# A change to a kernel

A Trainium2 kernel in raw Bass. Each change is traced through the code before it is run; then its result is given, and at the end why.

## The inputs

From the reference program:

~~~python
D_MODEL = 1024
BATCH = 1
SEQ = 256
DEPTH = 2
CONV_WIDTH = D_MODEL // 2
CONV_K = 3
N_HEADS = 8
QK_NOPE_DIM = 64
QK_ROPE_DIM = 32
V_HEAD_DIM = 64
QK_HEAD_DIM = QK_NOPE_DIM + QK_ROPE_DIM
Q_LORA_RANK = 256
KV_LORA_RANK = 128
ROPE_THETA = 10000.0
Q_BLOCK = 128
N_BRANCHES = 2
IN_COLS = 3 * CONV_WIDTH + Q_LORA_RANK + KV_LORA_RANK + QK_ROPE_DIM + N_BRANCHES * D_MODEL
N_EXPERTS = 16
N_GROUPS = 4
EXPERTS_PER_GROUP = N_EXPERTS // N_GROUPS
TOP_K = 2
D_EXPERT = 256
D_SHARED = 256
EPS = 1e-6
kernel_name = "hybrid_conv_mla_grouped_moe_adaln_encoder"
_drawn_inputs = setup_inputs
def setup_inputs(seed: int = 0) -> dict:
    key = jax.random.key(seed)
    ks = jax.random.split(key, 32)
    f32 = jnp.float32
    def nrm(k, shape, fan_in, mult=1.0):
        return jax.random.normal(k, shape, f32) * (mult * fan_in ** -0.5)
    def gain(k, shape):
        return 1.0 + 0.02 * jax.random.normal(k, shape, f32)
    x = jax.random.normal(ks[0], (BATCH, SEQ, D_MODEL), f32)
    c = jax.random.normal(ks[1], (BATCH, D_MODEL), f32)
    offset = jax.random.randint(ks[2], (BATCH, 1), 0, SEQ, dtype=jnp.int32)
    positions = jnp.broadcast_to(jnp.arange(SEQ, dtype=jnp.int32)[None, :], (BATCH, SEQ)) + offset
    L = DEPTH
    return {
        'x': x,
        'c': c,
        'positions': positions,
        'w_ada': nrm(ks[3], (L, D_MODEL, 6 * D_MODEL), D_MODEL, 0.5),
        'b_ada': 0.01 * jax.random.normal(ks[4], (L, 6 * D_MODEL), f32),
        'g_mix': gain(ks[5], (L, D_MODEL)),
        'g_ffn': gain(ks[6], (L, D_MODEL)),
        'w_in': nrm(ks[7], (L, D_MODEL, IN_COLS), D_MODEL),
        'conv_w': nrm(ks[8], (L, CONV_K, CONV_WIDTH), CONV_K),
        'g_q_a': gain(ks[9], (L, Q_LORA_RANK)),
        'w_uq': nrm(ks[10], (L, Q_LORA_RANK, N_HEADS * QK_HEAD_DIM), Q_LORA_RANK),
        'g_kv_a': gain(ks[11], (L, KV_LORA_RANK)),
        'w_ukv': nrm(ks[12], (L, KV_LORA_RANK, N_HEADS * (QK_NOPE_DIM + V_HEAD_DIM)), KV_LORA_RANK),
        'g_qn': gain(ks[13], (L, QK_HEAD_DIM)),
        'g_kn': gain(ks[14], (L, QK_HEAD_DIM)),
        'w_conv_out': nrm(ks[15], (L, CONV_WIDTH, D_MODEL), CONV_WIDTH),
        'w_attn_out': nrm(ks[16], (L, N_HEADS * V_HEAD_DIM, D_MODEL), N_HEADS * V_HEAD_DIM),
        'w_o': nrm(ks[17], (L, D_MODEL, D_MODEL), D_MODEL),
        'w_router': nrm(ks[18], (D_MODEL, N_EXPERTS), D_MODEL),
        'b_router': 0.01 * jax.random.normal(ks[19], (N_EXPERTS,), f32),
        'w_e_gate': nrm(ks[20], (L, N_EXPERTS, D_MODEL, D_EXPERT), D_MODEL),
        'w_e_up': nrm(ks[21], (L, N_EXPERTS, D_MODEL, D_EXPERT), D_MODEL),
        'w_e_down': nrm(ks[22], (L, N_EXPERTS, D_EXPERT, D_MODEL), D_EXPERT),
        'w_s_gate': nrm(ks[23], (L, D_MODEL, D_SHARED), D_MODEL),
        'w_s_up': nrm(ks[24], (L, D_MODEL, D_SHARED), D_MODEL),
        'w_s_down': nrm(ks[25], (L, D_SHARED, D_MODEL), D_SHARED),
    }
def setup_inputs(seed=0):
    import zlib
    import numpy as np
    out = dict(_drawn_inputs(seed))
    spreads = {}
    factors = {'g_q_a': 8.0, 'g_kv_a': 5.121, 'g_qn': 8.0, 'g_kn': 8.0}
    for name, (base, spread) in spreads.items():
        noise = np.random.default_rng([zlib.crc32(name.encode()), seed]).standard_normal(out[name].shape)
        drawn = base * np.exp(spread * noise) if base else spread * noise
        out[name] = __import__('jax').numpy.asarray(drawn.astype(out[name].dtype))
    for name, factor in factors.items():
        out[name] = (out[name] * factor).astype(out[name].dtype)
    return out
~~~

## The kernel

This version passes the check below. Parts that the changes do not touch are left out, as marked.

~~~python
from contextlib import ExitStack
import numpy as np
import concourse.bass as bass
from concourse import mybir
from concourse.alu_op_type import AluOpType as ALU
ACT = mybir.ActivationFunctionType
AX = mybir.AxisListType
F32 = mybir.dt.float32
BF16 = mybir.dt.bfloat16
I32 = mybir.dt.int32
F32R = mybir.dt.float32r
P = 128
EPS = 1e-6
ROPE_THETA = 10000.0
BANK = 512
SLOTS = 64
HIGH_BITS = -4096
CHUNK = 4096
RING = 5
class Signal:
    def __init__(self, sem, per_layer=1):
        self.sem, self.per_layer = sem, per_layer
    def __call__(self, layer, n=1):
        return self.sem, layer * self.per_layer + n
def trunk(nc, x, c, positions, w_ada, b_ada, g_mix, g_ffn, w_in, conv_w, g_q_a, w_uq, g_kv_a, w_ukv,
          g_qn, g_kn, w_conv_out, w_attn_out, w_o, w_router, b_router, w_e_gate, w_e_up, w_e_down,
          w_s_gate, w_s_up, w_s_down, out):
    _, S, D = x.shape
    L = w_in.shape[0]
    CW = w_conv_out.shape[1]
    QR, KR = w_uq.shape[1], w_ukv.shape[1]
    E, F = w_e_gate.shape[1], w_e_gate.shape[3]
    DH = g_qn.shape[1]
    NH = w_uq.shape[2] // DH
    VD = w_attn_out.shape[1] // NH
    ND = w_ukv.shape[2] // NH - VD
    RD = DH - ND
    HALF = RD // 2
    GRP = 4
    EPG = E // GRP
    T = S // P
    C = D // P
    NB = CW // P
    LAT = QR + KR + RD
    QB = QR // P
    PAIRS = E // 2
    GROUPS = S // SLOTS
    EXTRAS = 8
    assert 2 * S // SLOTS <= EXTRAS
    ITERS = EXTRAS // 2
    SCALE = DH ** -0.5
    FC = F // P
    UNITS = 22
    F_LOADED = 6 * 16
# ... lines 55 to 59 left out
    with ExitStack() as ctx:
        def sb(name, shape, dt=F32):
            return ctx.enter_context(nc.sbuf_tensor(name, shape, dt))
        def signal(name, per_layer=1):
            return Signal(ctx.enter_context(nc.semaphore(name)), per_layer)
# ... lines 65 to 73 left out
        ada_bias = sb("ada_bias", [P, 2, BANK])
        mod_cols = sb("mod_cols", [P, 2, 3, 2 * C])
        gain = sb("gain", [P, 2, 2, C])
        ident = sb("ident", [P, P])
        tri = sb("tri", [P, P], BF16)
        ones = sb("ones", [P, P], BF16)
        slot_id = sb("slot_id", [P, SLOTS])
        count_up = sb("count_up", [P, E + 1])
        lower = sb("lower", [P, GRP, EPG])
        b_router_sb = sb("b_router_sb", [P, E])
        head_gain = sb("head_gain", [P, L, 2, DH])
        NPRM = 2 * C + QB + 1 + 3 * NB
        cols = sb("cols", [P, L * NPRM])
        c_act = sb("c_act", [P, C, 32])
# ... lines 88 to 115 left out
        def over(name, start, shape):
            nc.sbuf_base = start
            t = nc.alloc_sbuf_tensor(name, shape, F32R)
            nc.sbuf_base = work_end
            return t
        def work_address(a):
            return work_end - 4 * (17928 - a)
        def part(a, *shape):
            n = int(np.prod(shape))
            names = "abcd"[:len(shape)]
            v = work[:, a:a + n]
            if len(shape) == 1:
                return v
            return v.rearrange(f"p ({' '.join(names)}) -> p {' '.join(names)}",
                               **{k: s for k, s in zip(names, shape)})
        xn = part(0, T, D)
        merged = part(0, C, S)
        cc_tmp = part(2048, 2, BANK)
        u = part(3072, NB, S + 2)
        yc = part(4104, NB, S)
        qk = part(5128, T, 2, NH, DH)
        sq = part(8200, 2 * NH, DH)
        lat_n = part(8200, T, QR + KR)
        v_sb = part(9736, T, NH, VD)
        qkT = part(10760, 2, 2, S)
        tanh_b = part(11784, C, S)
        oT = part(13832, NH // 2, S)
        probs = part(14856, 2, T, S)
        rot_tmp = part(14856, 4, 2 * NH, HALF)
        probsT = part(15880, 2, T, S)
# ... lines 146 to 168 left out
        NF = E * (GROUPS - 1)
        LEAD = 32
# ... lines 171 to 180 left out
        psum = ctx.enter_context(nc.psum_tensor("psum", [P, 8, BANK], F32))
# ... lines 182 to 190 left out
        consts = signal("consts_ready")
# ... lines 192 to 194 left out
        c_tanh = signal("c_tanh_ready")
        c_ready = signal("c_act_ready")
        angles_ready = signal("angles_ready")
        rope_ready = signal("cos_sin_ready")
        dve = signal("vector_step_done")
        pool = signal("pool_step_done")
        ada_sums = signal("ada_sums")
        ada_row_ready = signal("ada_row_ready")
        ada_turned = signal("ada_turned")
        mod_ready = signal("mod_columns_ready")
        gate_ready = signal("gate_row_ready", 2)
        gain_ready = signal("gain_ready", 2)
        x_squares = signal("x_squares_ready", 2)
# ... lines 208 to 222 left out
        unit_psum = signal("unit_in_psum", UNITS)
# ... lines 224 to 296 left out
        chunks, number = [], {}
        def chunk(key, pieces, freed_by):
            number[key] = len(chunks)
            chunks.append((pieces, freed_by))
        def ada_chunks(s, parts=range(4)):
            w = w_ada[s // 3, :, (s % 3) * 4 * BANK:(s % 3 + 1) * 4 * BANK].rearrange("(c p) n -> p c n", p=P)
            for i in parts:
                chunk(("ada", s, i), [(2, 0, 0, w[:, 2 * i:2 * i + 2, :])], ada_sums(0, 4 * s + i + 1))
        def in_chunk(l, key, a, n, freed_by):
            chunk((key, l), [(C, 0, 0, w_in[l, :, a:a + n].rearrange("(c p) n -> p c n", p=P))], freed_by)
        ada_chunks(0)
        for l in range(L):
            in_chunk(l, "lat", o_lat, LAT, lat_psum(l, T))
            in_chunk(l, "cc", o_cc, CW, unit_psum(l, 3))
# ... lines 311 to 340 left out
            for k in range(3):
                chunk(("extra", l, k), [], moe_psum(l))
        def slot(key, k):
            return ring[:, number[key] % RING, :].rearrange("p (k n) -> p k n", k=k)
        def loaded(key):
            n = number[key]
            return slot_loaded[n % RING].sem, 16 * len(pieces_before(n))
        def pieces_before(n):
            return [q for i in range(n % RING, n + 1, RING) for q in chunks[i][0]]
        PRM = {}
# ... lines 351 to 355 left out
        NROWS = at
        def col(name, l, i, n=1):
            return cols[:, PRM[name, l] + i:PRM[name, l] + i + n]
# ... lines 359 to 362 left out
        def _(sp):
            sp.wait_ge(c_loaded.sem, 16)
            def load_pair(l, j):
                slots = [ring[:, number["extra", l, k] % RING, :] for k in range(3)]
                for k in range(2):
                    e = sp.value_load(extra_expert[0:1, bass.ds(2 * j + k, 1)], min_val=0, max_val=E - 1)
                    dst = slots[k].rearrange("p (c n) -> p c n", c=C)
                    for at, w in ((0, w_e_gate), (F, w_e_up)):
                        sp.dma_start(dst[:, :, at:at + F], w[l, bass.ds(e, 1)].rearrange("e (c p) n -> p (e c) n", p=P)) \
                            .then_inc(x_loaded_w.sem, 16)
                    dst = slots[2].rearrange("p (k n) -> p k n", k=2 * FC)
                    sp.dma_start(dst[:, k * FC:(k + 1) * FC, :],
                                 w_e_down[l, bass.ds(e, 1)].rearrange("e (c p) n -> p (e c) n", p=P)) \
                        .then_inc(x_loaded_w.sem, 16)
            def load_first_extras(l):
                for k in range(3):
                    sp.wait_ge(*chunks[number["extra", l, k] - RING][1])
                sp.wait_ge(*extras_ready(l))
                listed = sp.value_load(n_extras[0:1, 0:1], min_val=0, max_val=EXTRAS)
                with sp.If(listed > 0):
                    load_pair(l, 0)
                return listed
            def load_further_extras(l, listed):
                before = sp.value_load(passes_before[0:1, 0:1], min_val=0, max_val=L * ITERS)
                with sp.Fori(1, ITERS) as j:
                    with sp.If(listed > 2 * j):
                        sp.wait_ge(x_free.sem, j + before + 1)
                        load_pair(l, j)
            for n, (pieces, _) in enumerate(chunks):
                for l in range(L):
                    if n == number["extra", l, 0]:
                        listed = load_first_extras(l)
                    if n == number["extra", l, 2] + RING - 2:
                        load_further_extras(l, listed)
                if n >= RING and pieces:
                    sp.wait_ge(*chunks[n - RING][1])
                for rows, a, at, src in pieces:
                    width = src.shape[2]
                    dst = ring[:, n % RING, :].rearrange("p (k n) -> p k n", k=rows)[:, a:a + src.shape[1], at:at + width]
                    sp.dma_start(dst, src).then_inc(slot_loaded[n % RING].sem, 16)
                if n == 0:
                    sp.dma_start(x_sb[:, :, :], x[0].rearrange("(t p) d -> p t d", p=P)).then_inc(x_loaded.sem, 16)
                if n == 1:
                    sp.wait_ge(params_loaded.sem, 16 * (9 + T))
                for l in range(L):
                    if n == number["cc", l]:
                        if l:
                            sp.wait_ge(*up_psum(l - 1, 2 * T))
                        sp.dma_start(uq_sb, w_uq[l].rearrange("(c p) n -> p c n", p=P)).then_inc(latw_loaded.sem, 16)
                        sp.dma_start(ukv_sb, w_ukv[l]).then_inc(latw_loaded.sem, 16)
                    if n == number["shared", l]:
                        if l:
                            sp.wait_ge(*s_down_psum(l - 1))
                        sp.dma_start(sdown_sb[:, :, :], w_s_down[l].rearrange("(c p) n -> p c n", p=P)) \
                            .then_inc(sdown_loaded.sem, 16)
            load_further_extras(L - 1, listed)
            sp.wait_ge(*moe_added(L - 1))
            sp.dma_start(out[0].rearrange("(t p) d -> p t d", p=P), x_sb[:, :, :]).then_inc(out_stored.sem, 16)
            sp.wait_ge(out_stored.sem, 16)
        @block.gpsimd
        def _(gp):
            step = [0]
            def link(ins):
                step[0] += 1
                ins.then_inc(pool.sem, 1)
                gp.wait_ge(pool.sem, step[0])
            link(gp.memset(ident[:, :], 0.0))
            gp.affine_select(out=ident[:, :], in_=ident[:, :], compare_op=ALU.not_equal, fill=1.0, base=0,
                             pattern=[[-1, P]], channel_multiplier=1).then_inc(consts.sem, 1)
            link(gp.memset(tri[:, :], 1.0))
            gp.affine_select(out=tri[:, :], in_=tri[:, :], compare_op=ALU.is_gt, fill=0.0, base=0,
                             pattern=[[1, P]], channel_multiplier=-1).then_inc(consts.sem, 1)
            gp.memset(ones[:, :], 1.0).then_inc(consts.sem, 1)
            gp.iota(ids_i, pattern=[[1, SLOTS]], base=-2 * S, channel_multiplier=0).then_inc(consts.sem, 1)
            gp.iota(count_i, pattern=[[1, E + 1]], base=0, channel_multiplier=0).then_inc(consts.sem, 1)
            gp.memset(minus_half[:, :], -0.5).then_inc(consts.sem, 1)
            gp.wait_ge(*consts(0, 6))
            def power(l, n, width):
                gp.wait_ge(*ms_ready(l, n))
                gp.tensor_tensor(rstd[:, 0:width], mean_sq[:, 0:width], minus_half[:, 0:width], ALU.pow) \
                    .then_inc(rstd_ready.sem, 1)
                gp.wait_ge(*rstd_ready(l, n))
            def gates(l, which):
                gp.wait_ge(*ada_row_ready(0, 3 * l + 2 + which))
                if l:
                    gp.wait_ge(*(mix_added if which == 0 else moe_added)(l - 1))
                first = 0 if which == 0 else 2
                for j in range(2):
                    q = 32 * (first + j)
                    ins = gp.partition_broadcast(gate_rows[:, which, j * BANK:(j + 1) * BANK], ada_row[q:q + 1, :], P)
                    if j == 0:
                        link(ins)
                ins.then_inc(gate_ready.sem, 1)
                gp.wait_ge(*gate_ready(l, which + 1))
            for l in range(L):
                power(l, 1, T)
                power(l, 2, 2 * T)
                power(l, 3, 2 * NH)
                power(l, 4, 2 * NH)
                gates(l, 0)
                gates(l, 1)
                power(l, 5, T)
        @block.scalar
        def _(act):
            def load_bias(s):
                if s >= 2:
                    act.wait_ge(*ada_row_ready(0, s - 1))
                for j in range(4):
                    a = ((s % 3) * 4 + j) * BANK
                    act.dma_start(ada_bias[32 * j:32 * j + 32, s % 2, :],
                                  b_ada[s // 3, a:a + BANK].partition_broadcast(32)) \
                        .then_inc(bias_loaded[s % 2].sem, 16)
# ... lines 475 to 494 left out
            def mod_columns(s, bank):
                act.wait_ge(*ada_turned(0, s + 1))
                src = psum[:, bank, :].rearrange("p (b j r) -> p j b r", b=4, r=32)[:, :, :, 0]
                nc.scalar.activation(mod_cols[:, (s // 3) % 2, s % 3, :].rearrange("p (j b) -> p j b", b=4), src,
                                     ACT.Identity).then_inc(mod_ready.sem, 1)
                if s + 2 < 3 * L:
                    load_bias(s + 2)
            def square_x(l, which):
                if which:
                    act.wait_ge(*mix_added(l))
                elif l:
                    act.wait_ge(*moe_added(l - 1))
                else:
                    act.wait_ge(x_loaded.sem, 16)
                for t in range(T):
                    ins = nc.scalar.activation(xn[:, t, :], x_sb[:, t, :], ACT.Square, accum_out=sumsq[:, t, 0:1])
                ins.then_inc(x_squares.sem, 1)
            def modulate_half(l, which):
                act.wait_ge(*gain_ready(l, which + 1))
                for b in range(2):
                    act.wait_ge(*xnT_ready(l, 4 * which + b + 1))
                    for k in range(2):
                        q = 2 * b + k
                        ins = nc.scalar.activation(hT[:, q, :], psum[:, 3 + b, k * S:(k + 1) * S], ACT.Identity,
                                                   bias=sh_of(l, which)[:, q:q + 1],
                                                   scale=gain[:, l % 2, which, q:q + 1])
                ins.then_inc(hT_act.sem, 1)
# ... lines 522 to 526 left out
            for l in range(L):
# ... lines 528 to 536 left out
                def copy_cc(j):
                    act.wait_ge(*unit_psum(l, 2 * j + 1))
                    nc.scalar.activation(cc_tmp[:, j, :], psum[:, 0, :], ACT.Identity).then_inc(cc_ready.sem, 1)
# ... lines 540 to 560 left out
                def square_qk(t):
                    act.wait_ge(*qkv_copied(l, 2 * t + 2))
                    act.wait_ge(*lat_ready(l, t + 1))
                    if t:
                        act.wait_ge(*ms_ready(l, 3))
                    nc.scalar.activation(sq[:, :, :], qk[:, t].rearrange("p a h d -> p (a h) d"), ACT.Square) \
                        .then_inc(qk_squares.sem, 1)
                def copy_ya(j):
                    act.wait_ge(*unit_psum(l, 7 + j))
                    nc.scalar.activation(merged[:, 2 * j:2 * j + 2, :].rearrange("p c s -> p (c s)"),
                                         psum[:, j % 2, :], ACT.Identity, scale=0.5).then_inc(ya_ready.sem, 1)
                def tanh_unit(n):
                    act.wait_ge(*unit_psum(l, n + 1))
                    if n < 14:
                        j = n - 10
                        if j >= 2:
                            act.wait_ge(*ga_used(l, j - 1))
                        nc.scalar.activation(tanh_a[:, j % 2, :], psum[:, n % 2, :], ACT.Tanh, scale=0.5) \
                            .then_inc(ga_tanh.sem, 1)
                    else:
                        j = n - 14
                        nc.scalar.activation(tanh_b[:, 2 * j:2 * j + 2, :].rearrange("p c s -> p (c s)"),
                                             psum[:, n % 2, :], ACT.Tanh, scale=0.5).then_inc(gb_tanh.sem, 1)
# ... lines 584 to 590 left out
                def copy_qkT(h):
                    act.wait_ge(*qkT_psum(l, h + 1))
                    if h >= 2:
                        act.wait_ge(*scores_psum(l, h - 1))
                    nc.scalar.activation(qkT[0:DH, h % 2].rearrange("p a s -> p (a s)"), psum[0:DH, 2, :],
                                         ACT.Identity).then_inc(qkT_ready.sem, 1)
                copy_qkT(0)
                for h in range(NH):
# ... lines 599 to 604 left out
                        ins = nc.scalar.activation(probs[:, h % 2, t, :], psum[:, 4 + h % 2, t * S:(t + 1) * S], ACT.Exp,
                                                   bias=bias_m[:, h % 2, t:t + 1], scale=SCALE,
                                                   accum_out=denom[:, h % 2, t:t + 1])
                    ins.then_inc(exp_done.sem, 1)
                    if h < 7:
                        tanh_unit(11 + h)
                    if h == 4:
                        mod_columns(3 * l + 1, 3)
                    act.wait_ge(*pT_psum(l, h + 1))
                    if h >= 2:
                        act.wait_ge(*pv_psum(l, h - 1))
                    nc.scalar.activation(probsT[:, h % 2].rearrange("p a s -> p (a s)"), psum[:, 6, :],
                                         ACT.Identity).then_inc(pT_ready.sem, 1)
                mod_columns(3 * l + 2, 3)
                square_x(l, 1)
                modulate_half(l, 1)
                if l + 1 < L:
                    mod_columns(3 * l + 3, 7)
                act.wait_ge(*router_psum(l))
                nc.scalar.activation(router_out[0:E, :], psum[0:E, 5, 0:S], ACT.Identity).then_inc(router_copied.sem, 1)
# ... lines 625 to 643 left out
                def copy_y(i):
                    act.wait_ge(*down_psum(l, 2 * i + 1))
                    nc.scalar.activation(y[:, 0:BANK], psum[:, 7, :], ACT.Identity).then_inc(y_act.sem, 1)
# ... lines 647 to 679 left out
        def _(ve):
            step = [0]
            def link(ins):
                step[0] += 1
                ins.then_inc(dve.sem, 1)
                ve.wait_ge(dve.sem, step[0])
            for i in range(HALF):
                nc.vector.memset(freq[:, i:i + 1], float(np.float32(ROPE_THETA ** (-i / HALF))))
            nc.vector.memset(passes_f[:, :], 0.0)
            link(nc.vector.memset(lower[:, :, :], 0.0))
            for i in range(1, GRP):
                ins = nc.vector.memset(lower[:, i, 0:i], 1.0)
            link(ins)
            ve.wait_ge(*consts(0, 6))
            nc.vector.tensor_copy(slot_id[:, :], ids_i)
            link(nc.vector.tensor_copy(count_up[:, :], count_i))
            ve.wait_ge(*c_tanh(0))
            link(nc.vector.scalar_tensor_tensor(out=c_tmp[:, 1, :], in0=c_tmp[:, 0, :], scalar=1.0,
                                                in1=psum[:, 5, 0:C], op0=ALU.add, op1=ALU.mult))
            nc.vector.tensor_scalar(c_act[:, :, :], c_tmp[:, 1, :].unsqueeze(2).broadcast_to([P, C, 32]), 0.5, None,
# ... lines 700 to 722 left out
            def mean_squares(l, n, outs):
                for k, (dst, src, width) in enumerate(outs):
                    ins = nc.vector.tensor_scalar(dst, src, 1.0 / width, EPS, ALU.mult, ALU.add)
                ins.then_inc(ms_ready.sem, 1)
                ve.wait_ge(*rstd_ready(l, n))
            def norm_x(l, which):
                ve.wait_ge(*x_squares(l, which + 1))
                mean_squares(l, 5 if which else 1, [(mean_sq[:, 0:T], sumsq[:, :, 0], D)])
                for t in range(T):
                    ins = nc.vector.tensor_scalar(xn[:, t, :], x_sb[:, t, :], rstd[:, t:t + 1], None, ALU.mult)
                ins.then_inc(xn_ready.sem, 1)
            def add_bias(s, bank):
                ve.wait_ge(*ada_sums(0, 4 * s + 4))
                ve.wait_ge(bias_loaded[s % 2].sem, 64 * (s // 2 + 1))
                if s:
                    ve.wait_ge(*ada_turned(0, s))
                    if s % 3 == 0:
                        ve.wait_ge(*gate_ready(s // 3 - 1, 2))
                    elif s % 3 == 2:
                        ve.wait_ge(*gate_ready(s // 3, 1))
                nc.vector.tensor_tensor(ada_row[:, :], psum[:, bank, :], ada_bias[:, s % 2, :], ALU.add) \
                    .then_inc(ada_row_ready.sem, 1)
            def gains(s):
                l, k = divmod(s, 3)
                ve.wait_ge(*mod_ready(0, s + 1))
                which = 0 if k == 0 else 1
                nc.vector.scalar_tensor_tensor(out=gain[:, l % 2, which, :], in0=sc_of(l, which), scalar=1.0,
                                               in1=col("g_ffn" if which else "g_mix", l, 0, C),
                                               op0=ALU.add, op1=ALU.mult).then_inc(gain_ready.sem, 1)
                ve.wait_ge(*gain_ready(l, which + 1))
            def modulate_half(l, which):
                for b in range(2, 4):
                    ve.wait_ge(*xnT_ready(l, 4 * which + b + 1))
                    for k in range(2):
                        q = 2 * b + k
                        ins = nc.vector.tensor_scalar(hT[:, q, :], psum[:, 3 + b, k * S:(k + 1) * S],
                                                      gain[:, l % 2, which, q:q + 1], sh_of(l, which)[:, q:q + 1],
                                                      ALU.mult, ALU.add)
                ins.then_inc(hT_dve.sem, 1)
# ... lines 762 to 767 left out
            for l in range(L):
# ... lines 769 to 782 left out
                for j in range(2):
                    ve.wait_ge(*cc_ready(l, j + 1))
                    ve.wait_ge(*unit_psum(l, 2 * j + 2))
                    nc.vector.tensor_tensor(u[:, 2 * j:2 * j + 2, 1:S + 1],
                                            psum[:, 1, :].rearrange("p (c s) -> p c s", c=2),
# ... lines 788 to 799 left out
                for j in range(2):
                    ve.wait_ge(*unit_psum(l, 5 + j))
                    nc.vector.tensor_tensor(yc[:, 2 * j:2 * j + 2, :], psum[:, j, :].rearrange("p (c s) -> p c s", c=2),
                                            yc[:, 2 * j:2 * j + 2, :], ALU.mult).then_inc(conv_ready.sem, 1)
# ... lines 804 to 825 left out
                def gate_a(j):
                    ve.wait_ge(*ga_tanh(l, j + 1))
                    ve.wait_ge(*ya_ready(l, j + 1))
                    m = merged[:, 2 * j:2 * j + 2, :].rearrange("p c s -> p (c s)")
                    nc.vector.scalar_tensor_tensor(out=m, in0=tanh_a[:, j % 2, :], scalar=1.0, in1=m,
                                                   op0=ALU.add, op1=ALU.mult).then_inc(ga_used.sem, 1)
                def copy_oT(j):
                    ve.wait_ge(*pv_psum(l, 2 * j + 2))
                    nc.vector.tensor_copy(oT[:, j, :], psum[:, 7, 0:S]).then_inc(oT_ready.sem, 1)
                gate_a(0)
                for h in range(NH):
                    ve.wait_ge(*scores_psum(l, h + 1))
                    link(nc.vector.tensor_reduce(top[:, h % 2, :], psum[:, 4 + h % 2, :].rearrange("p (t s) -> p t s", t=T),
                                                 AX.X, ALU.max))
                    nc.vector.tensor_scalar(bias_m[:, h % 2, :], top[:, h % 2, :], -SCALE, None, ALU.mult) \
                        .then_inc(bias_ready.sem, 1)
                    ve.wait_ge(*exp_done(l, h + 1))
                    link(nc.vector.reciprocal(denom[:, h % 2, :], denom[:, h % 2, :]))
                    for t in range(T):
                        ins = nc.vector.tensor_scalar(probs[:, h % 2, t, :], probs[:, h % 2, t, :],
                                                      denom[:, h % 2, t:t + 1], None, ALU.mult)
                    ins.then_inc(probs_ready.sem, 1)
                    if h < 3:
                        gate_a(1 + h)
                    if h == 3:
                        add_bias(3 * l + 1, 3)
                    if h >= 2 and h % 2 == 0:
                        copy_oT(h // 2 - 1)
                add_bias(3 * l + 2, 3)
                copy_oT(NH // 2 - 1)
                gains(3 * l + 2)
                for j in range(4):
                    ve.wait_ge(*unit_psum(l, 19 + j))
                    ve.wait_ge(*gb_tanh(l, j + 1))
                    nc.vector.scalar_tensor_tensor(out=cc_tmp[:, j % 2, :],
                                                   in0=tanh_b[:, 2 * j:2 * j + 2, :].rearrange("p c s -> p (c s)"),
                                                   scalar=1.0, in1=psum[:, j % 2, :], op0=ALU.add, op1=ALU.mult) \
                        .then_inc(yb_gated.sem, 1)
                    ve.wait_ge(*yb_gated(l, j + 1))
                    m = merged[:, 2 * j:2 * j + 2, :].rearrange("p c s -> p (c s)")
                    nc.vector.scalar_tensor_tensor(out=m, in0=cc_tmp[:, j % 2, :], scalar=0.5, in1=m,
                                                   op0=ALU.mult, op1=ALU.add).then_inc(merged_ready.sem, 1)
                def add_gated(which, sig, order, done):
                    ve.wait_ge(*gate_ready(l, which + 1))
                    for n, (t, half) in enumerate(order):
                        if sig is mix_psum:
                            ve.wait_ge(*sig(l, n + 1))
                        tmp = cc_tmp[:, n % 2, :]
                        xs = x_sb[:, t, half * BANK:(half + 1) * BANK]
                        link(nc.vector.tensor_tensor(tmp, psum[:, 2 * t + half, :],
                                                     gate_rows[:, which, half * BANK:(half + 1) * BANK], ALU.mult))
                        ins = nc.vector.tensor_tensor(xs, xs, tmp, ALU.add)
                    ins.then_inc(done.sem, 1)
                add_gated(0, mix_psum, [(t, h) for h in range(2) for t in range(T)], mix_added)
                norm_x(l, 1)
                if l + 1 < L:
                    add_bias(3 * l + 3, 7)
                modulate_half(l, 1)
                if l + 1 < L:
                    gains(3 * l + 3)
                nc.vector.tensor_scalar(x_masked.bitcast(I32), xn.bitcast(I32), HIGH_BITS, None, ALU.bitwise_and) \
                    .then_inc(masked_ready.sem, 1)
# ... lines 888 to 890 left out
                R = lambda k: r_small[:, k, :]
# ... lines 892 to 896 left out
                def first_ranks(values, groups, n, rank):
                    full = [P, groups, n, n]
                    v = values.rearrange("p (g i) -> p g i", i=n)
                    vi, vj = v.unsqueeze(3).broadcast_to(full), v.unsqueeze(2).broadcast_to(full)
                    low = lower[:, :, :].unsqueeze(1).broadcast_to(full)
                    a, b, d = (pairwise[:, k, 0:groups] for k in range(3))
                    nc.vector.tensor_tensor(a, vj, vi, ALU.is_gt)
                    link(nc.vector.tensor_tensor(b, vj, vi, ALU.is_equal))
                    link(nc.vector.tensor_tensor(d, b, low, ALU.mult))
                    link(nc.vector.tensor_tensor(b, a, d, ALU.add))
                    link(nc.vector.tensor_reduce(rank.rearrange("p (g i) -> p g i", i=n), b, AX.X, ALU.add))
# ... lines 908 to 1050 left out
                ve.wait_ge(*moe_psum(l))
                add_gated(1, moe_psum, [(t, h) for t in range(T) for h in range(2)], moe_added)
        @block.tensor
        def _(pe):
            def turn(dst, src):
                return nc.tensor.transpose(dst, src, ident[0:src.shape[0], 0:src.shape[0]])
            def ada_products(s, bank, parts=range(4)):
                for i in parts:
                    pe.wait_ge(*loaded(("ada", s, i)))
                    w = slot(("ada", s, i), 2)
                    for k in range(2):
                        q = 2 * i + k
                        for j in range(4):
                            ins = nc.tensor.matmul(psum[32 * j:32 * j + 32, bank, :], c_act[:, q, :],
                                                   w[:, k, j * BANK:(j + 1) * BANK], start=q == 0, stop=q == C - 1)
                    ins.then_inc(ada_sums.sem, 1)
            def ada_turn(s, bank):
                pe.wait_ge(*ada_row_ready(0, s + 1))
                for b in range(4):
                    ins = turn(psum[:, bank, b * P:(b + 1) * P], ada_row[:, b * P:(b + 1) * P])
                ins.then_inc(ada_turned.sem, 1)
            def turn_x(l, which):
                pe.wait_ge(*xn_ready(l, which + 1))
                for b in range(4):
                    for k in range(2):
                        for t in range(T):
                            q = 2 * b + k
                            ins = turn(psum[:, 3 + b, k * S + t * P:k * S + (t + 1) * P], xn[:, t, q * P:(q + 1) * P])
                    ins.then_inc(xnT_ready.sem, 1)
            def unit(l, n, w, src, k, a):
                b = n % 2
                if n >= 2:
                    pe.wait_ge(*bank_emptied(l, n))
                for m in range(2):
                    for q in range(k):
                        ins = nc.tensor.matmul(psum[:, b, m * S:(m + 1) * S], w[:, q, a + m * P:a + (m + 1) * P],
                                               src[:, q, :], start=q == 0, stop=q == k - 1)
                ins.then_inc(unit_psum.sem, 1)
            def bank_emptied(l, n):
                p = n - 2
# ... lines 1091 to 1097 left out
                    return ya_ready(l, p - 5)
                if p < 14:
                    return ga_tanh(l, p - 9)
                if p < 18:
                    return gb_tanh(l, p - 13)
                return yb_gated(l, p - 17)
            pe.wait_ge(*consts(0, 6))
            pe.wait_ge(c_loaded.sem, 16)
            turn(psum[:, 5, 0:C], c_rows).then_inc(c_psum.sem, 1)
            pe.wait_ge(*c_ready(0))
            ada_products(0, 7)
            pe.wait_ge(params_loaded.sem, 16 * (9 + T))
            turn(psum[:, 6, 0:NROWS], rows[0:NROWS, :]).then_inc(cols_psum.sem, 1)
            ada_turn(0, 7)
            for l in range(L):
                turn_x(l, 0)
                pe.wait_ge(*hT_act(l, 1))
                pe.wait_ge(*hT_dve(l, 1))
                pe.wait_ge(*loaded(("lat", l)))
                w = slot(("lat", l), C)
                for t in range(T):
# ... lines 1119 to 1122 left out
                def conv_unit(n, key, a):
                    pe.wait_ge(*loaded((key, l)))
                    unit(l, n, slot((key, l), C), hT, C, a)
                conv_unit(0, "cc", 0)
# ... lines 1127 to 1133 left out
                conv_unit(3, "cx", S)
                def up_q(t, bank):
                    for a, n in ((0, BANK), (BANK, NH * DH - BANK)):
                        for q in range(QB):
                            ins = nc.tensor.matmul(psum[:, bank + a // BANK, 0:n], latT[:, q, t * P:(t + 1) * P],
                                                   uq_sb[:, q, a:a + n], start=q == 0, stop=q == QB - 1)
                    ins.then_inc(up_psum.sem, 1)
                def up_kv(t, bank):
                    for a in range(2):
                        ins = nc.tensor.matmul(psum[:, bank + a, :], latT[:, QB, t * P:(t + 1) * P],
                                               ukv_sb[:, a * BANK:(a + 1) * BANK], start=True, stop=True)
                    ins.then_inc(up_psum.sem, 1)
# ... lines 1146 to 1158 left out
                def gate_unit(n):
                    key = ("ga%d" if n < 14 else "gb%d") % ((n - 10) % 4 // 2)
                    pe.wait_ge(*loaded((key, l)))
                    unit(l, n, slot((key, l), C), hT, C, (n % 2) * S)
                def turn_qk(h):
                    if h:
                        pe.wait_ge(*qkT_ready(l, h))
                    for a in range(2):
                        for t in range(T):
                            ins = turn(psum[0:DH, 2, a * S + t * P:a * S + (t + 1) * P], qk[:, t, a, h, :])
                    ins.then_inc(qkT_psum.sem, 1)
                def turn_probs(h):
                    pe.wait_ge(*probs_ready(l, h + 1))
                    if h:
                        pe.wait_ge(*pT_ready(l, h))
                    for k in range(T):
                        for t in range(T):
                            ins = turn(psum[:, 6, k * S + t * P:k * S + (t + 1) * P],
                                       probs[:, h % 2, t, k * P:(k + 1) * P])
                    ins.then_inc(pT_psum.sem, 1)
                def apply_probs(h):
                    pe.wait_ge(*pT_ready(l, h + 1))
                    if h >= 2 and h % 2 == 0:
                        pe.wait_ge(*oT_ready(l, h // 2))
                    a = (h % 2) * VD
                    for k in range(T):
                        ins = nc.tensor.matmul(psum[a:a + VD, 7, 0:S], v_sb[:, k, h, :], probsT[:, h % 2, k, :],
                                               start=k == 0, stop=k == T - 1)
                    ins.then_inc(pv_psum.sem, 1)
# ... lines 1188 to 1191 left out
                for h in range(NH):
# ... lines 1193 to 1198 left out
                        ins = nc.tensor.matmul(psum[:, 4 + h % 2, t * S:(t + 1) * S],
                                               qkT[0:DH, h % 2, 0, t * P:(t + 1) * P], qkT[0:DH, h % 2, 1, :],
                                               start=True, stop=True)
                    ins.then_inc(scores_psum.sem, 1)
                    if h < 7:
                        gate_unit(11 + h)
                    if h < 4:
                        ada_products(3 * l + 1, 3, [h])
                    elif h == 4:
                        ada_turn(3 * l + 1, 3)
                    else:
                        if h == 5:
                            pe.wait_ge(*mod_ready(0, 3 * l + 2))
                        ada_products(3 * l + 2, 3, [h - 5] if h < 7 else [2, 3])
                    turn_probs(h)
                    if h:
                        apply_probs(h - 1)
                ada_turn(3 * l + 2, 3)
                apply_probs(NH - 1)
                pe.wait_ge(*oT_ready(l, NH // 2))
                pe.wait_ge(*loaded(("attn", l)))
                for j in range(4):
                    unit(l, 18 + j, slot(("attn", l), NB), oT, NB, j * S)
                pe.wait_ge(*merged_ready(l, 4))
                pe.wait_ge(*mod_ready(0, 3 * l + 3))
                for half in range(2):
                    pe.wait_ge(*loaded((f"wo{half}", l)))
                    w = slot((f"wo{half}", l), C)
                    for t in range(T):
                        for q in range(C):
                            ins = nc.tensor.matmul(psum[:, 2 * t + half, :], merged[:, q, t * P:(t + 1) * P], w[:, q, :],
                                                   start=q == 0, stop=q == C - 1)
                        ins.then_inc(mix_psum.sem, 1)
                if l + 1 < L:
                    ada_products(3 * l + 3, 7)
                turn_x(l, 1)
                if l + 1 < L:
                    ada_turn(3 * l + 3, 7)
                pe.wait_ge(*hT_act(l, 2))
                pe.wait_ge(*hT_dve(l, 2))
                for q in range(C):
                    ins = nc.tensor.matmul(psum[0:E, 5, 0:S], router_sb[:, q, :], hT[:, q, :], start=q == 0,
                                           stop=q == C - 1)
                ins.then_inc(router_psum.sem, 1)
                pe.wait_ge(*loaded(("shared", l)))
                w = slot(("shared", l), C)
                def shared_block(m, bank, sig=None):
                    for q in range(C):
                        ins = nc.tensor.matmul(psum[:, bank, (m % FC) * S:(m % FC + 1) * S], w[:, q, m * P:(m + 1) * P],
                                               hT[:, q, :], start=q == 0, stop=q == C - 1)
                    if sig:
                        ins.then_inc(sig.sem, 1)
# ... lines 1251 to 1258 left out
                if l + 1 < L:
                    pe.wait_ge(*mod_ready(0, 3 * l + 4))
                nc.tensor.matmul(psum[:, 7, 0:E], tri[:, :], sel_b[:, 0, :], start=True, stop=True)
                nc.tensor.matmul(psum[:, 7, E:2 * E], ones[:, :], sel_b[:, 0, :], start=True, stop=False)
# ... lines 1263 to 1317 left out
                def turn_act(i):
                    pe.wait_ge(*act_ready(l, i + 1))
                    if i:
                        pe.wait_ge(*y_dve(l, i))
                    for q in range(FC):
                        ins = turn(psum[:, 6, q * P:(q + 1) * P], e_act[:, i % 2, q * P:(q + 1) * P])
                    ins.then_inc(aT_psum.sem, 1)
# ... lines 1325 to 1338 left out
                def add_tokens(i):
                    pe.wait_ge(*y_act(l, i + 1))
                    pe.wait_ge(*y_dve(l, i + 1))
                    for t in range(T):
                        for half in range(2):
                            ins = nc.tensor.matmul(psum[:, 2 * t + half, :], combT[:, i, t * P:(t + 1) * P],
                                                   y[:, half * BANK:(half + 1) * BANK], start=False,
                                                   stop=i == PAIRS - 1)
                    ins.then_inc(added_psum.sem, 1)
# ... lines 1348 to 1410 left out
_INS = ["x", "c", "positions", "w_ada", "b_ada", "g_mix", "g_ffn", "w_in", "conv_w", "g_q_a", "w_uq", "g_kv_a",
        "w_ukv", "g_qn", "g_kn", "w_conv_out", "w_attn_out", "w_o", "w_router", "b_router", "w_e_gate", "w_e_up",
        "w_e_down", "w_s_gate", "w_s_up", "w_s_down"]
def kernel(**inputs):
# ... lines 1415 to 1418 left out
    for name in _INS:
        a = np.ascontiguousarray(inputs[name])
        arrays[f"in_{name}"] = a
        args.append(nc.dram_tensor(f"in_{name}", a.shape, mybir.dt.from_np(a.dtype), kind="ExternalInput").ap())
    shape = arrays["in_x"].shape
    args.append(nc.dram_tensor("out_0", shape, F32, kind="ExternalOutput").ap())
# ... lines 1425 to 1428 left out
~~~

## The check

Each version is built for the chip and then run in the instruction-level simulator with its race detector on. The run must end, and the outputs must be finite and agree with the reference within bounds. A version can fail by a data race, a semaphore race, a deadlock, NaN or inf, wrong values, a read of memory that it has not written, or a refusal by the build. The simulator fills memory that was never written with NaN and refuses most reads of bytes that still belong to an earlier tile.

## Change 1, to the kernel above

~~~diff
--- before.py
+++ after.py
@@ -77,6 +77,7 @@
         ident = sb("ident", [P, P])
         tri = sb("tri", [P, P], BF16)
         ones = sb("ones", [P, P], BF16)
+        ones_f = sb("ones_f", [P, 32])
         slot_id = sb("slot_id", [P, SLOTS])
         count_up = sb("count_up", [P, E + 1])
         lower = sb("lower", [P, GRP, EPG])
@@ -136,6 +137,7 @@
         qk = part(5128, T, 2, NH, DH)
         sq = part(8200, 2 * NH, DH)
         lat_n = part(8200, T, QR + KR)
+        ada_acc = part(3072, 4 * BANK)
         v_sb = part(9736, T, NH, VD)
         qkT = part(10760, 2, 2, S)
         tanh_b = part(11784, C, S)
@@ -198,7 +200,9 @@
         rope_ready = signal("cos_sin_ready")
         dve = signal("vector_step_done")
         pool = signal("pool_step_done")
-        ada_sums = signal("ada_sums")
+        ada_products_done = signal("ada_products_done", 4)
+        ada_scaled = signal("ada_rows_scaled", 8)
+        ada_in_psum = signal("ada_in_psum", 2)
         ada_row_ready = signal("ada_row_ready")
         ada_turned = signal("ada_turned")
         mod_ready = signal("mod_columns_ready")
@@ -301,7 +305,8 @@
         def ada_chunks(s, parts=range(4)):
             w = w_ada[s // 3, :, (s % 3) * 4 * BANK:(s % 3 + 1) * 4 * BANK].rearrange("(c p) n -> p c n", p=P)
             for i in parts:
-                chunk(("ada", s, i), [(2, 0, 0, w[:, 2 * i:2 * i + 2, :])], ada_sums(0, 4 * s + i + 1))
+                chunk(("ada", s, i), [(2, 0, 0, w[:, 2 * i:2 * i + 2, :])],
+                      ada_scaled(s // 3, 4 * (s % 3) - 3 + i) if s % 3 else ada_products_done(s // 3, i + 1))
         def in_chunk(l, key, a, n, freed_by):
             chunk((key, l), [(C, 0, 0, w_in[l, :, a:a + n].rearrange("(c p) n -> p c n", p=P))], freed_by)
         ada_chunks(0)
@@ -433,10 +438,11 @@
             gp.affine_select(out=tri[:, :], in_=tri[:, :], compare_op=ALU.is_gt, fill=0.0, base=0,
                              pattern=[[1, P]], channel_multiplier=-1).then_inc(consts.sem, 1)
             gp.memset(ones[:, :], 1.0).then_inc(consts.sem, 1)
+            gp.memset(ones_f[:, :], 1.0).then_inc(consts.sem, 1)
             gp.iota(ids_i, pattern=[[1, SLOTS]], base=-2 * S, channel_multiplier=0).then_inc(consts.sem, 1)
             gp.iota(count_i, pattern=[[1, E + 1]], base=0, channel_multiplier=0).then_inc(consts.sem, 1)
             gp.memset(minus_half[:, :], -0.5).then_inc(consts.sem, 1)
-            gp.wait_ge(*consts(0, 6))
+            gp.wait_ge(*consts(0, 7))
             def power(l, n, width):
                 gp.wait_ge(*ms_ready(l, n))
                 gp.tensor_tensor(rstd[:, 0:width], mean_sq[:, 0:width], minus_half[:, 0:width], ALU.pow) \
@@ -608,14 +614,14 @@
                     ins.then_inc(exp_done.sem, 1)
                     if h < 7:
                         tanh_unit(11 + h)
-                    if h == 4:
+                    if h == 5:
                         mod_columns(3 * l + 1, 3)
                     act.wait_ge(*pT_psum(l, h + 1))
                     if h >= 2:
                         act.wait_ge(*pv_psum(l, h - 1))
                     nc.scalar.activation(probsT[:, h % 2].rearrange("p a s -> p (a s)"), psum[:, 6, :],
                                          ACT.Identity).then_inc(pT_ready.sem, 1)
-                mod_columns(3 * l + 2, 3)
+                mod_columns(3 * l + 2, 4)
                 square_x(l, 1)
                 modulate_half(l, 1)
                 if l + 1 < L:
@@ -690,7 +696,7 @@
             for i in range(1, GRP):
                 ins = nc.vector.memset(lower[:, i, 0:i], 1.0)
             link(ins)
-            ve.wait_ge(*consts(0, 6))
+            ve.wait_ge(*consts(0, 7))
             nc.vector.tensor_copy(slot_id[:, :], ids_i)
             link(nc.vector.tensor_copy(count_up[:, :], count_i))
             ve.wait_ge(*c_tanh(0))
@@ -732,7 +738,7 @@
                     ins = nc.vector.tensor_scalar(xn[:, t, :], x_sb[:, t, :], rstd[:, t:t + 1], None, ALU.mult)
                 ins.then_inc(xn_ready.sem, 1)
             def add_bias(s, bank):
-                ve.wait_ge(*ada_sums(0, 4 * s + 4))
+                ve.wait_ge(*(ada_in_psum(s // 3, s % 3) if s % 3 else ada_products_done(s // 3, 4)))
                 ve.wait_ge(bias_loaded[s % 2].sem, 64 * (s // 2 + 1))
                 if s:
                     ve.wait_ge(*ada_turned(0, s))
@@ -832,6 +838,21 @@
                 def copy_oT(j):
                     ve.wait_ge(*pv_psum(l, 2 * j + 2))
                     nc.vector.tensor_copy(oT[:, j, :], psum[:, 7, 0:S]).then_inc(oT_ready.sem, 1)
+                def scale_rows(s, i, parts=range(2)):
+                    ve.wait_ge(*loaded(("ada", s, i)))
+                    w = slot(("ada", s, i), 2)
+                    for k in parts:
+                        q = 2 * i + k
+                        if q == 0:
+                            ins = nc.vector.tensor_scalar(ada_acc, w[:, 0, :], c_act[:, 0, 0:1], None, ALU.mult)
+                        else:
+                            ins = nc.vector.scalar_tensor_tensor(out=ada_acc, in0=w[:, k, :], scalar=c_act[:, q, 0:1],
+                                                                 in1=ada_acc, op0=ALU.mult, op1=ALU.add)
+                        if k == 0:
+                            link(ins)
+                        else:
+                            ins.then_inc(ada_scaled.sem, 1)
+                            ve.wait_ge(*ada_scaled(s // 3, 4 * (s % 3) - 3 + i))
                 gate_a(0)
                 for h in range(NH):
                     ve.wait_ge(*scores_psum(l, h + 1))
@@ -847,13 +868,17 @@
                     ins.then_inc(probs_ready.sem, 1)
                     if h < 3:
                         gate_a(1 + h)
-                    if h == 3:
-                        add_bias(3 * l + 1, 3)
+                    if h < 4:
+                        if h == 0:
+                            ve.wait_ge(*unit_psum(l, 10))
+                        scale_rows(3 * l + 1, h)
+                    elif h < 7:
+                        if h == 4:
+                            add_bias(3 * l + 1, 3)
+                        scale_rows(3 * l + 2, h - 4)
                     if h >= 2 and h % 2 == 0:
                         copy_oT(h // 2 - 1)
-                add_bias(3 * l + 2, 3)
                 copy_oT(NH // 2 - 1)
-                gains(3 * l + 2)
                 for j in range(4):
                     ve.wait_ge(*unit_psum(l, 19 + j))
                     ve.wait_ge(*gb_tanh(l, j + 1))
@@ -865,6 +890,9 @@
                     m = merged[:, 2 * j:2 * j + 2, :].rearrange("p c s -> p (c s)")
                     nc.vector.scalar_tensor_tensor(out=m, in0=cc_tmp[:, j % 2, :], scalar=0.5, in1=m,
                                                    op0=ALU.mult, op1=ALU.add).then_inc(merged_ready.sem, 1)
+                    if j < 2:
+                        scale_rows(3 * l + 2, 3, [j])
+                add_bias(3 * l + 2, 4)
                 def add_gated(which, sig, order, done):
                     ve.wait_ge(*gate_ready(l, which + 1))
                     for n, (t, half) in enumerate(order):
@@ -878,6 +906,7 @@
                     ins.then_inc(done.sem, 1)
                 add_gated(0, mix_psum, [(t, h) for h in range(2) for t in range(T)], mix_added)
                 norm_x(l, 1)
+                gains(3 * l + 2)
                 if l + 1 < L:
                     add_bias(3 * l + 3, 7)
                 modulate_half(l, 1)
@@ -1054,8 +1083,8 @@
         def _(pe):
             def turn(dst, src):
                 return nc.tensor.transpose(dst, src, ident[0:src.shape[0], 0:src.shape[0]])
-            def ada_products(s, bank, parts=range(4)):
-                for i in parts:
+            def ada_products(s, bank):
+                for i in range(4):
                     pe.wait_ge(*loaded(("ada", s, i)))
                     w = slot(("ada", s, i), 2)
                     for k in range(2):
@@ -1063,7 +1092,13 @@
                         for j in range(4):
                             ins = nc.tensor.matmul(psum[32 * j:32 * j + 32, bank, :], c_act[:, q, :],
                                                    w[:, k, j * BANK:(j + 1) * BANK], start=q == 0, stop=q == C - 1)
-                    ins.then_inc(ada_sums.sem, 1)
+                    ins.then_inc(ada_products_done.sem, 1)
+            def ada_reduce(s, bank):
+                pe.wait_ge(*ada_scaled(s // 3, 4 * (s % 3)))
+                for j in range(4):
+                    ins = nc.tensor.matmul(psum[32 * j:32 * j + 32, bank, :], ones_f[:, :],
+                                           ada_acc[:, j * BANK:(j + 1) * BANK], start=True, stop=True)
+                ins.then_inc(ada_in_psum.sem, 1)
             def ada_turn(s, bank):
                 pe.wait_ge(*ada_row_ready(0, s + 1))
                 for b in range(4):
@@ -1101,7 +1136,7 @@
                 if p < 18:
                     return gb_tanh(l, p - 13)
                 return yb_gated(l, p - 17)
-            pe.wait_ge(*consts(0, 6))
+            pe.wait_ge(*consts(0, 7))
             pe.wait_ge(c_loaded.sem, 16)
             turn(psum[:, 5, 0:C], c_rows).then_inc(c_psum.sem, 1)
             pe.wait_ge(*c_ready(0))
@@ -1202,26 +1237,24 @@
                     ins.then_inc(scores_psum.sem, 1)
                     if h < 7:
                         gate_unit(11 + h)
-                    if h < 4:
-                        ada_products(3 * l + 1, 3, [h])
-                    elif h == 4:
+                    if h == 4:
+                        ada_reduce(3 * l + 1, 3)
+                    elif h == 5:
                         ada_turn(3 * l + 1, 3)
-                    else:
-                        if h == 5:
-                            pe.wait_ge(*mod_ready(0, 3 * l + 2))
-                        ada_products(3 * l + 2, 3, [h - 5] if h < 7 else [2, 3])
                     turn_probs(h)
                     if h:
                         apply_probs(h - 1)
-                ada_turn(3 * l + 2, 3)
                 apply_probs(NH - 1)
                 pe.wait_ge(*oT_ready(l, NH // 2))
                 pe.wait_ge(*loaded(("attn", l)))
                 for j in range(4):
                     unit(l, 18 + j, slot(("attn", l), NB), oT, NB, j * S)
+                ada_reduce(3 * l + 2, 4)
                 pe.wait_ge(*merged_ready(l, 4))
-                pe.wait_ge(*mod_ready(0, 3 * l + 3))
+                pe.wait_ge(*mod_ready(0, 3 * l + 2))
                 for half in range(2):
+                    if half:
+                        ada_turn(3 * l + 2, 4)
                     pe.wait_ge(*loaded((f"wo{half}", l)))
                     w = slot((f"wo{half}", l), C)
                     for t in range(T):
@@ -1231,6 +1264,7 @@
                         ins.then_inc(mix_psum.sem, 1)
                 if l + 1 < L:
                     ada_products(3 * l + 3, 7)
+                pe.wait_ge(*mod_ready(0, 3 * l + 3))
                 turn_x(l, 1)
                 if l + 1 < L:
                     ada_turn(3 * l + 3, 7)
~~~

### Trace

**Step 1. The hunks in order.**
- `ones_f` [P, 32] F32 is added, 128 bytes per partition.
- `ada_acc = part(3072, 4 * BANK)` covers work words 3072..5119.
- `ada_sums` is replaced by `ada_products_done` (4 per layer), `ada_scaled` (8) and `ada_in_psum` (2).
- `ada_chunks` gets new release signals.
- Pool adds a memset, and the `consts` count goes from 6 to 7 on three engines.
- ScalarE moves `mod_columns(3l+1, 3)` to h == 5 and reads bank 4 for 3l+2.
- VectorE gets `scale_rows`. `add_bias(3l+1)` moves to h == 4, `add_bias(3l+2, 4)` goes after the merge, and `gains` goes after `norm_x`.
- TensorE gets `ada_reduce`. Its `mod_ready` waits move, and `ada_turn(3l+2, 4)` sits between the two `wo` halves.

**Step 2. The arithmetic.** The old form summed `c_act[:, q, :]` against `w[:, k, ...]` over q = 0..7 and the partitions. The new one forms `ada_acc[p, n] = sum_q w_q[p, n] * c_act[p, q]`, and `ones_f` then sums the partitions. `c_act` repeats one value over its 32 columns, so `c_act[:, q, 0:1]` is the right scalar. q == 0 overwrites and later q add. A slot row is 4096/2 = 2048 words, equal to 4 * BANK. Each output is 32 rows of one bank with start and stop set, in its own quadrant. The values agree.

**Step 3. Operand legality.** Each vector op has its two SBUF tensors and pointer scalar starting at partition 0. The reduce has K = 128, M = 32, N = 512. Does `ones_f` against work mix types in a new way? `c_act` (same F32 default) already multiplies ring slots, and `merged` from work multiplies those same slots. Nothing printed makes the new pairing different in kind. The work and ring declarations are left out.

**Step 4. Semaphore values.** For s = 1, `4 * (s % 3) - 3 + i` gives 1..4; for s = 2 it gives 5..8. `ada_reduce` waits for 4 and 8. Layer 1 adds 8, so s = 4 gives 9..12. `ada_in_psum` is 1, 2, then 3, 4. `ada_products_done` is 1..4 for s = 0 and 5..8 for s = 3. Each semaphore has one incrementing engine. Pool's consts increments number ident, tri, ones, ones_f, two iotas and minus_half: 7, matching.

**Step 5. What does `ada_acc` overwrite?** `u` is 3072..4103 and `yc` is 4104..5127; `qk` begins at 5128, so it is untouched. `yc` is read by units 6..9. At h == 0 the line `ve.wait_ge(*unit_psum(l, 10))` precedes the first write, so those matmuls are complete. The reads of `u` feed `yc`, whose `conv_ready` precedes those units. Could `u[:, :, 0]` and `u[:, :, S+1]` hold zeros set only once? The padding memset lies in left-out lines, so layer 1 cannot be settled here. Work is shared with overlays made by `over` and `work_address`, but their addresses are left out too. This stays an open risk.

**Step 6. Order inside `scale_rows`.** k = 0 is linked; k = 1 increments `ada_scaled` and VectorE waits for it. Every accumulation therefore sees the previous one complete, which the Trainium skill on VectorE requires, since its DRAIN does not make a same-engine read-after-write safe. For (3l+2, 3), j = 0 runs k = 0 and j = 1 runs k = 1. The slot is released only by the latter, so the repeated `loaded` wait still names the live chunk.

**Step 7. Reuse of `ada_acc`.** At h == 4, `add_bias(3l+1, 3)` waits `ada_in_psum(l, 1)` before `scale_rows(3l+2, 0)` overwrites the accumulator. TensorE's read is finished. The second reduce is awaited by `add_bias(3l+2, 4)`, ahead of VectorE's later phase writes. ScalarE's later ones follow `ada_turned`.

**Step 8. Bank 3.** The reduce comes at h = 4, VectorE reads at h = 4, the turn at h = 5 waits `ada_row_ready(3l+2)`, and ScalarE reads at h = 5. The removed h == 5 wait on `mod_ready(3l+2)` protected bank 3 from further products. These have gone from the bank. Mix writes reach bank 3 only after the retained `mod_ready(0, 3 * l + 2)`.

**Step 9. Bank 4.** It last held scores for h = 6. `turn_probs(6)` waited `probs_ready(l, 7)`, which follows both the maximum and the exponent reads. The second reduce comes later. `ada_turn(3l+2, 4)` waits for the bias add's read. `turn_x(l, 1)` rewrites bank 4 after `mod_ready(0, 3 * l + 3)`, incremented by the copy out. Mix uses banks 0..3 only, so no bank conflict arises there.

**Step 10. Is there a cycle around h = 3..5?** TensorE at h = 4 waits for scale (3l+1, 3), done by VectorE at h = 3. That needs scores 3 and exp 3, both issued before. VectorE's `add_bias` at h = 4 needs that reduce, which precedes `turn_probs(4)`; `probs_ready(l, 5)` is given first. TensorE's turn at h = 5 needs only that add. ScalarE needs only that turn before its `pT_psum` wait.

**Step 11. The ring.** The chunk order is left out. The former consumption order suggests ga0, a10, ga1, a11, a12, gb0, a13, gb1, a20, a21, a22, a23, attn, wo0, wo1. With five slots, a20 waits for a11, a22 for gb0, attn for gb1 (unit 17, h = 6) and wo0 for a20. a23 is now used after unit 18, which needs attn, but attn does not need a23's slot. No cycle shows in this order.

**Step 12. The tail.** VectorE finishes the merge and adds bias for 3l+2; its `gate_ready(l, 1)` wait needs only `ada_row_ready(3l+2)` and the previous layer. TensorE runs half 0, turns, then runs half 1. ScalarE copies the columns, then squares x after `mix_added`. VectorE's `norm_x` gets those squares, Pool passes `gates(l, 1)` and gives power 5, and `gains` then finds `mod_ready(3l+3)`. ScalarE's `modulate_half` waits `gain_ready(l, 2)`. This closes for l = 0 and for l = 1, where `mod_ready` ends at 6.

**Step 13. Bias loads and `ada_row`.** `load_bias(3)` follows `mod_columns(1)` at h = 5 and `load_bias(4)` follows `mod_columns(2)`; both precede their adds. Overwriting `ada_row` for s = 2 waits `ada_turned(0, 2)` and `gate_ready`; s = 3 waits for the second gate.

**Step 14. Weighing.** No certain fault appears. The riskiest new access is the `ada_acc` write over `u` and `yc`, closed on the printed lines by `unit_psum(l, 10)`. What remains is the unseen padding initialisation, where a single memset would give wrong values in layer 1, and the unseen chunk order. The forecast is a pass.

Verdict before the run: it passes the check (chance of passing: 83 in 100).

### Result

The version passed the check.

## Why change 1 passed

A near version deadlocked:

~~~text
DeadlockException: Deadlock detected!
simulate(): machine quiescent with 8 timeline(s) still parked — deadlock:
  Core 0: PE waits for ACT, ACT waits for PE.
  The program has branches, so an instruction said to be still to come may never run.
  Core 0: PE is stuck at I-3099 (EventSemaphore, just before kernel.py:1262): mod_columns_ready (Sem129) is 2 and must be >= 3. ACT I-855 (Activation, kernel.py:504) would add 1, but ACT is stuck at it; 3 more instructions would add to it.
[cut]
~~~

From that version to this one:

~~~diff
--- before.py
+++ after.py
@@ -894,5 +894,4 @@
                         scale_rows(3 * l + 2, 3, [j])
                 add_bias(3 * l + 2, 4)
-                gains(3 * l + 2)
                 def add_gated(which, sig, order, done):
                     ve.wait_ge(*gate_ready(l, which + 1))
@@ -908,4 +907,5 @@
                 add_gated(0, mix_psum, [(t, h) for h in range(2) for t in range(T)], mix_added)
                 norm_x(l, 1)
+                gains(3 * l + 2)
                 if l + 1 < L:
                     add_bias(3 * l + 3, 7)
@@ -1252,5 +1252,5 @@
                 ada_reduce(3 * l + 2, 4)
                 pe.wait_ge(*merged_ready(l, 4))
-                pe.wait_ge(*mod_ready(0, 3 * l + 3))
+                pe.wait_ge(*mod_ready(0, 3 * l + 2))
                 for half in range(2):
                     if half:
@@ -1265,4 +1265,5 @@
                 if l + 1 < L:
                     ada_products(3 * l + 3, 7)
+                pe.wait_ge(*mod_ready(0, 3 * l + 3))
                 turn_x(l, 1)
                 if l + 1 < L:
~~~

The riskiest place is the turn moved between the two `wo` halves. ScalarE's `mod_columns(3 * l + 2, 4)` waits `ada_turned(0, 3l+3)`, which TensorE raises only in `ada_turn(3 * l + 2, 4)` at `half` == 1. TensorE may therefore wait for no more than `mod_ready(0, 3 * l + 2)` before the loop: 2 in layer 0, given by the copy at h == 5.

The near version waited there for `mod_ready(0, 3 * l + 3)`. Its message fits: the semaphore "is 2 and must be >= 3", and the ScalarE instruction that would add 1 is itself stuck. The semaphore that holds ScalarE is not in the printed part; by the code it is `ada_turned`.

The wait for 3 now stands before `turn_x(l, 1)`, past the turn. There it keeps the transposes into bank 4 behind ScalarE's read of the columns. The value 2 kept before the loop holds mix writes to bank 3 behind the first column copy.

Moving `gains` was not needed to break this cycle, by the code (not run alone): `add_bias` precedes it, and the turn needs no `mix_added`.

The deciding rule is from the code: a queue must not wait on a value whose producer needs a later instruction of that queue.

On a chip. No chip run of this version is shown, and a pass in the simulator leaves that open.

The trace in hindsight. The forecast was right. Steps 8, 9 and 12 decided it: the retained wait for 3l+2, "TensorE runs half 0, turns, then runs half 1", and bank 4 rewritten only after 3l+3. Recounted: `consts` 7; `ada_acc` words 3072 to 5119; `ada_scaled` 1 to 4 and 5 to 8; `mod_ready` ends at 6. Step 5's padding doubt, step 11's chunk order, which is a guess, and step 3's dtypes rested on left-out lines. The pass settles their outcome in the simulator, not the unseen lines. Step 14 ranked the `ada_acc` overlay as the riskiest access; the near run shows that the placement of the `mod_ready` wait was just as fragile.

To carry over. When a signalling step is moved later in one engine's queue, check every wait in that queue ahead of its new place: none may require a count that another engine gives only after that step.
